# A change to a kernel

A Trainium2 kernel in raw Bass. Each change is traced through the code before it is run; then its result is given, and at the end why.

## The inputs

From the reference program:

~~~python
D_MODEL = 1024
BATCH = 1
SEQ = 512
DEPTH = 2
GRID_W = 64
CTX_LEN = 256
BRANCH = 256
MIX_WIDTH = 4 * BRANCH
CONV_K = 3
ATT_HEADS = 4
ATT_KV_HEADS = 2
HEAD_DIM = 64
ROPE_THETA = 10000.0
Q_BLOCK = 128
HG_HEADS = 4
HG_DK = BRANCH // HG_HEADS
HG_DV = BRANCH // HG_HEADS
HG_CHUNK = 64
FN_GROUPS = 4
FN_DIM = BRANCH // FN_GROUPS
EPS = 1e-6
IN_SPLITS = (256, 256, 256, 256,
             256, 128, 128, 256,
             256, 256, 256, 256, 256,
             256, 256)
IN_COLS = 3584
DEPTH_2 = 1
MEM_LEN = 256
ATTN_HEADS = 8
ATTN_KV_HEADS = 2
ATTN_HEAD_DIM = 64
ATTN_GROUP = ATTN_HEADS // ATTN_KV_HEADS
WINDOW = 128
ATTN_BLOCK = 128
DN_HEADS = 4
DN_HEAD_K = 128
DN_HEAD_V = 128
DN_CONV = 5
DN_CHUNK = 64
N_DIRS = 2
CROSS_HEADS = 4
CROSS_HEAD_DIM = D_MODEL // CROSS_HEADS
D_FF = -(-8 * D_MODEL // (3 * 256)) * 256
ATTN_WIDTH = ATTN_HEADS * ATTN_HEAD_DIM
DN_WIDTH = DN_HEADS * DN_HEAD_V
MIX_WIDTH_2 = ATTN_WIDTH + DN_WIDTH
_drawn_inputs = setup_inputs
def setup_inputs(seed=0):
    out = dict(first_inputs(seed))
    for name, value in second_inputs(seed + 1).items():
        if name != "x":
            out[name + "_2"] = value
    return out
def setup_inputs(seed=0):
    import zlib
    import numpy as np
    out = dict(_drawn_inputs(seed))
    spreads = {}
    factors = {'ctx': 6.41,
     'q_norm_g': 8.0,
     'k_norm_g': 8.0,
     'hgrn_lb': 4.22,
     'hgrn_norm_g': 2.711,
     'g_dn_out_2': 4.08,
     'attn_sink_2': 41.129,
     'g_mix_post_2': 3.407,
     'g_cross_pre_2': 4.478,
     'g_mem_2': 2.889,
     'g_cross_post_2': 12.92,
     'g_ffn_pre_2': 10.842,
     'g_ffn_post_2': 22.671}
    for name, (base, spread) in spreads.items():
        noise = np.random.default_rng([zlib.crc32(name.encode()), seed]).standard_normal(out[name].shape)
        drawn = base * np.exp(spread * noise) if base else spread * noise
        out[name] = __import__('jax').numpy.asarray(drawn.astype(out[name].dtype))
    for name, factor in factors.items():
        out[name] = (out[name] * factor).astype(out[name].dtype)
    return out
~~~

## The kernel

This version passes the check below. Parts that the changes do not touch are left out, as marked.

~~~python
from contextlib import ExitStack
import numpy as np
import concourse.bass as bass
from concourse import mybir
F32 = mybir.dt.float32
F32R = mybir.dt.float32r
I32 = mybir.dt.int32
ALU = mybir.AluOpType
ACT = mybir.ActivationFunctionType
AX = mybir.AxisListType
P = 128
D = 1024
# ... lines 13 to 15 left out
CH = 128
NCH, NLAT = TOK // CH, LAT // CH
EPS = 1e-6
DEPTH = 2
HD = 64
RING = 5
CHUNK = KT * P
HG_LEVELS = 6
# ... lines 24 to 31 left out
N_MOD = 3 * KT
MOD_FIRST = 2 * KT
N_GATE = N_MOD - MOD_FIRST
FOURIER_CHUNKS = {0: NLAT // 2 + 1, 1: NLAT // 2}
def chunk_plan():
    at, plan = 0, {}
# ... lines 38 to 63 left out
    at, out = 0, {}
# ... lines 65 to 68 left out
CONST_COLS, N_CONST = table([("ident", P), ("ones", P), ("pick", 2), ("pad", 62), ("ones_head", P), ("rot_pair", P), ("cos", LAT), ("sin", LAT),
# ... lines 70 to 80 left out
    at, plan = 0, {}
# ... lines 82 to 92 left out
def build(nc, tokens, mem, positions, weights, const_d, const2_d, par_d, out):
    with ExitStack() as ctx:
        def sb(name, shape, dt=F32):
            return ctx.enter_context(nc.sbuf_tensor(name, shape, dt))
        def sem(name):
            return ctx.enter_context(nc.semaphore(name))
# ... lines 99 to 118 left out
        wide_ps = ctx.enter_context(nc.psum_tensor("wide_ps", [P, 2, 1024], F32))
        pair_ps = ctx.enter_context(nc.psum_tensor("pair_ps", [P, 1024], F32))
        duo_ps = ctx.enter_context(nc.psum_tensor("duo_ps", [P, 1024], F32))
        xn_t = xn[:, :].rearrange("p (k t) -> p k t", k=KT)
        cst = {n: const[:, a:b] for n, (a, b) in CONST_COLS.items()}
# ... lines 124 to 127 left out
        row_max, neg_max, row_sum, row_inv = (small[:, 168 + 8 * n:176 + 8 * n] for n in range(4))
# ... lines 129 to 151 left out
        dve_chain, act_chain, pool_chain = sem("dve_chain"), sem("act_chain"), sem("pool_chain")
# ... lines 153 to 171 left out
        at_s, at_max, at_exp, at_p, at_pt_ps, at_pt, at_o_ps, at_out = (
            sem(n) for n in ("at_s", "at_max", "at_exp", "at_p", "at_pt_ps", "at_pt", "at_o_ps", "at_out"))
# ... lines 174 to 197 left out
        def keys_of(c):
            return (0, TOK) if c < NLAT else (LAT, TOK)
        ATT0 = {0: 0, 1: len(att_pairs(0))}
        ATT_TURNS = [3 if c < NLAT else 1 for ly in range(DEPTH) for _, c in att_pairs(ly)]
        TURN0 = [sum(ATT_TURNS[0:p]) for p in range(len(ATT_TURNS) + 1)]
        level_count = lambda ly, j, l, d: ((2 * ly + j) * HG_LEVELS + l) * 2 + d + 1
        qk_square, qk_root, qk_turned = root, qe_2[:, :], state_flat
        SILU_TILES = list(HQ) + [t + j for t in (HZ, AZ, FZ, CZ) for j in range(2)]
        def qk_tiles(ly):
            return [(AQ, width(ly, AQ)), (AQ + 1, width(ly, AQ)), (AK, TOK)]
        def hg_order(d):
# ... lines 209 to 214 stand in the diff
        ft_buf = xn[:, 2 * TOK:2 * TOK + 12 * 2 * P].rearrange("p (t f) -> p t f", f=2 * P)
        def ft_groups(ly):
            return [(s, j, 2 * g) for s in (0, 1)[:2 - ly] for j in range(2) for g in range((NLAT, 2)[s] // 2)]
        ft_units = lambda ly: [(s, j) for s in (0, 1)[:2 - ly] for j in range(2)]
        FT_GROUP0 = {0: 0, 1: len(ft_groups(0))}
        ft_group_count = lambda s, j: (2, 4, 5, 6)[2 * s + j]
        ft_bank = lambda s, j: (duo_ps, pair_ps)[s][:, 512 * j:512 * j + 512]
        ft_group_bank = lambda g: (pair_ps[:, :], wide_ps[:, 1, :])[g % 4 // 2][:, 512 * (g % 2):512 * (g % 2) + 512]
# ... lines 223 to 226 left out
        mod_ps = [duo_ps[:, 512 + 2 * N_MOD * ly:512 + 2 * N_MOD * (ly + 1)] for ly in range(DEPTH)]
        def mod_row_ps(ly, b):
            if ly == 0 and b < 4:
                return wide_ps[:, b % 2, 0:2 * P]
            if ly == 0 and b < KT:
                return pair_ps[:, 512 * (b % 2):512 * (b % 2) + 2 * P]
            return duo_ps[:, 768:1024]
        first_mod_ps = lambda b: duo_ps[:, 512 * (1 - b % 2):512 * (1 - b % 2) + 2 * MOD_FIRST]
# ... lines 235 to 262 left out
        tile_2 = place(22 * LAT).rearrange("p (n t) -> p n t", t=LAT)
# ... lines 264 to 310 left out
        row_max2, neg_max2, row_sum2, row_inv2, sink_e = (small[:, 212 + 4 * n:216 + 4 * n] for n in range(5))
# ... lines 312 to 359 left out
        WIN = [(i, c) for i in range(4) for c in range(NLAT)]
        win_bank = lambda n, r: wide_ps[:, n % 2, 512 * r:512 * r + 512]
        win_turned = pair_ps[:, :].rearrange("p (r t) -> p r t", r=2)
        win_stat = lambda v, n: v[:, 2 * (n % 2):2 * (n % 2) + 2]
        CROSS = [(hd, c) for hd in range(4) for c in range(NLAT)]
        def window_keys(c):
            a, b = max(c - 1, 0), min(c + 2, NLAT)
            return a * P, b * P, (a - c + 1) * P, (b - c + 1) * P
# ... lines 368 to 374 left out
        w_s, w_max, w_exp, w_p, w_pt_ps, w_pt, w_o_ps, w_out_s = (
            sem(n) for n in ("w_s", "w_max", "w_exp", "w_p", "w_pt_ps", "w_pt", "w_o_ps", "w_out"))
# ... lines 377 to 395 left out
        def _(sp):
# ... lines 397 to 412 left out
            with sp.Fori(0, turns) as turn:
                for s in range(RING):
                    sp.wait_ge(chunk_used, turn * RING + (lead - RING + s + 1))
                    sp.dma_start(ring[:, s, :], weights[turn * RING + (lead + s)]).then_inc(landed[s], 16)
# ... lines 417 to 425 left out
        def _(pool):
            def link(ins):
                pool_count[0] += 1
                ins.then_inc(pool_chain, 1)
                pool.wait_ge(pool_chain, pool_count[0])
# ... lines 431 to 449 left out
            def split_mix(ly):
# ... lines 451 to 456 left out
                pool.wait_ge(at_out, ATT0[ly] + len(att_pairs(ly)) // 2)
# ... lines 458 to 506 left out
            for n, c in enumerate(DN_CHUNKS):
                for d in range(2):
                    qk = dn_qk(dn_unit(d, chunk_at(d, c)))
                    pool.tensor_tensor(qk, qk, cst2[f"tri{d}"].unsqueeze(1).broadcast_to([P, 4, CH]), ALU.mult).then_inc(dn_qk_ready, 1)
# ... lines 511 to 520 left out
            pool.wait_ge(w_out_s, len(WIN))
# ... lines 522 to 535 left out
        def _(act):
            act_count = [0]
            def link(ins):
                act_count[0] += 1
                ins.then_inc(act_chain, 1)
                act.wait_ge(act_chain, act_count[0])
# ... lines 542 to 549 left out
            def inverse_root(dst, src, scale, done):
                logs_and_exps()
                link(act.activation(dst, src, ACT.Ln, bias=eps[:, 0:1], scale=scale))
                act.activation(dst, dst, ACT.Exp, scale=-0.5).then_inc(done, 1)
# ... lines 554 to 577 left out
            def evacuate(stage, tile, chunks, w, dst, func=ACT.Copy, rows=P, bank=None, at=0):
# ... lines 579 to 583 left out
                act.activation(dst, wide_ps[0:rows, g % 2 if bank is None else bank, at:at + w], func).then_inc(evacuated, 1)
# ... lines 585 to 606 left out
            def modulate(ly):
                for k in range(KT):
                    act.wait_ge(mod_ready, (2 * (k + 1), 2 * KT + 2)[ly])
                    act.wait_ge(scaled, 8 * ly + k + 1)
                    for s, (a, b) in enumerate(pieces(TOK)):
                        act.activation(xn_t[:, k, a:b], xn_t[:, k, a:b], ACT.Identity, bias=mod[:, ly, k, s:s + 1],
                                       scale=mod_scale[:, ly, k, s:s + 1]).then_inc(xn_ready, 1)
# ... lines 614 to 618 left out
            def lower_bounds():
                act.wait_ge(lb_ready, 1)
                act.activation(lb, lb_e, other(ACT.Sigmoid)).then_inc(lb_ready, 1)
                act.activation(lb_rest, lb_e, other(ACT.Sigmoid), scale=-1.0).then_inc(lb_ready, 1)
            def gates(ly, j, d):
                f, k, one = hg_f(d), hg_k(j, d), slice(2 * d + j, 2 * d + j + 1)
                ins = act.activation(f, k, other(ACT.Sigmoid))
                if ly == 0:
                    act.activation(k, k, ACT.Sigmoid, scale=-1.0).then_inc(hg_gate, 1)
# ... lines 628 to 631 left out
                act.activation(k, k, ACT.Copy, scale=lb_rest[:, one]).then_inc(hg_gate, 1)
# ... lines 633 to 660 left out
            def values_by_token(ly, j):
# ... lines 662 to 664 left out
                act.activation(hg_v, duo_ps[:, 0:TOK].rearrange("p (c f) -> p c f", c=NCH), ACT.Copy).then_inc(vt_ready, 1)
# ... lines 666 to 695 left out
            def attention_exps(ly, n):
                p, (a, b) = ATT0[ly] + n, keys_of(att_pairs(ly)[n][1])
                for r in range(2):
                    m = 2 * p + r
                    act.wait_ge(at_max, m + 1)
                    act.activation(pair_probs(p)[:, r * (b - a):(r + 1) * (b - a)], wide_ps[:, r, a:b], ACT.Exp,
                                   bias=neg_max[:, m % 4:m % 4 + 1], scale=HD ** -0.5,
                                   accum_out=row_sum[:, m % 4:m % 4 + 1]).then_inc(at_exp, 1)
            def attention(ly):
                act.wait_ge(vt_ps, 3 * ly + 3)
                act.activation(v_tok, pair_ps[:, 0:TOK].rearrange("p (c f) -> p c f", c=NCH), ACT.Copy).then_inc(vt_ready, 1)
# ... lines 707 to 723 stand in the diff
                if p >= 2:
                    act.wait_ge(at_o_ps, p - 1)
                act.activation(pair_probs_t(p)[:, 512 * q:512 * q + 512], turn_bank(g), ACT.Copy).then_inc(at_pt, 1)
            def fourier_copy(ly, g):
                act.wait_ge(ft_a_ps, FT_GROUP0[ly] + g + 1)
# ... lines 729 to 733 left out
            def output(ly):
                act.wait_ge(mod_ready, 2 * KT + 3)
                for n in range(KT):
# ... lines 737 to 753 left out
                    for s, (a, b) in enumerate(pieces(w)):
                        ins = act.activation(resid[:, n % 2, a:b], wide_ps[:, g % 2, a:b], ACT.Copy,
                                             scale=mod[:, ly, 2 * KT + n, s:s + 1])
# ... lines 757 to 860 left out
            def first_gate_steps():
                act.wait_ge(gate_step, G_SUM)
                logs_and_exps()
                act.activation(beta, ab[:, :, 8:16], ACT.Exp, scale=-1.0).then_inc(gate_step, 1)
                link(act.activation(g_soft, g_tok, ACT.Abs))
                link(act.activation(g_soft, g_soft, ACT.Exp, scale=-1.0))
                act.activation(g_soft, g_soft, ACT.Ln, bias=1.0).then_inc(gate_step, 1)
                act.activation(a_exp, prm["a_log"], ACT.Exp).then_inc(gate_step, 1)
            weight_leads("proj_2", 1)
            evacuate("ab_2", 0, PLAN["ab_2"] + 1, LAT, ab_rows, rows=32)
            for t in range(22):
# ... lines 872 to 875 left out
                if t == CUM_TILE + 1:
                    act.wait_ge(gate_step, G_CUM)
                    logs_and_exps()
                    act.activation(g_exp, g_neg, ACT.Exp, scale=-1.0).then_inc(gate_step, 1)
# ... lines 880 to 882 left out
                if 0 <= q < 12:
                    act.wait_ge(cv_sum, q + 1)
                    act.activation(tile_2[:, DQ2 + q, :], conv_y[q % 2], other(ACT.Silu)).then_inc(cv_ready, 1)
                n = t - DQ2 - 3
                if 0 <= n < 8:
# ... lines 888 to 890 left out
                    act.activation(l2_square[:, n % 2, :], tile_2[:, DQ2 + n, :], ACT.Square).then_inc(l2_sq, 1)
# ... lines 892 to 898 left out
            act.activation(v_tok[:, 0:NLAT, :], duo_ps[:, 0:LAT].rearrange("p (c f) -> p c f", c=NLAT), ACT.Copy).then_inc(v2_ready, 1)
            def window_transposed(n):
                a, b, _, _ = window_keys(WIN[n][1])
                act.wait_ge(w_pt_ps, n + 1)
                if n >= 2:
                    act.wait_ge(w_o_ps, n - 1)
                act.activation(probs_t(n)[:, 0:2 * (b - a)].rearrange("p (r t) -> p r t", r=2), win_turned[:, :, 0:b - a],
                               ACT.Copy).then_inc(w_pt, 1)
            for n in range(len(WIN) + 2):
# ... lines 908 to 911 left out
                a, b, _, _ = window_keys(WIN[n][1])
                act.wait_ge(w_max, n + 1)
                for r in range(2):
                    p = probs(n)[:, r * (b - a):(r + 1) * (b - a)]
                    one = slice(2 * (n % 2) + r, 2 * (n % 2) + r + 1)
                    act.activation(p, p, ACT.Exp, bias=neg_max2[:, one], accum_out=row_sum2[:, one]).then_inc(w_exp, 1)
                act.activation(win_stat(sink_e, n), win_stat(sink_e, n), ACT.Exp).then_inc(w_exp, 1)
# ... lines 919 to 924 left out
            for n, c in enumerate(DN_CHUNKS):
                for d in range(2):
# ... lines 927 to 936 left out
                    if c != chunk_at(d, 0):
                        if d and n >= 2:
                            act.wait_ge(dn_qg, DN_GROWN[n - 2])
                        act.activation(q_grow(0, c) if d == 0 else dn_grow(n), ps, ACT.Exp).then_inc(dn_grown, 1)
                    act.activation(s_decay[:, c, 4 * d:4 * d + 4], ps[:, :, last], ACT.Exp).then_inc(dn_g_used, 1)
                    act.wait_ge(act_chain, done)
                    act.activation(e, e, ACT.Exp, scale=-1.0).then_inc(dn_e_ready, 1)
# ... lines 944 to 951 left out
            for v in (tri_across, tri_straight):
                act.activation(v, zero[:, 0:1].broadcast_to([P, 2048]), ACT.Copy).then_inc(tri_placed, 1)
            for n in range(2):
                act.wait_ge(dn_p_ps, n + 1)
                act.activation(dn_corner(n), dn_bank(6 + n), ACT.Copy, scale=-1.0).then_inc(dn_p, 1)
# ... lines 957 to 985 left out
            def gained_leads(n, gain, before, stage):
                weight_leads(stage, 2)
                for k in range(KT):
                    act.wait_ge(x_ready, before + k + 1)
                    act.activation(as_r(lead_tile(k)[:, 0:LAT]), x_2[:, k, :], ACT.Copy, scale=prm[gain][:, k:k + 1]).then_inc(norm_lead, 1)
# ... lines 991 to 996 left out
            for m in range(len(CROSS) + 2):
# ... lines 998 to 1002 left out
                if m < len(CROSS):
                    one = slice(m % 4, m % 4 + 1)
# ... lines 1005 to 1007 left out
                    act.activation(probs(m)[:, 0:CTX], quad(m)[:, 0:CTX], ACT.Exp, bias=neg_max2[:, one],
                                   scale=256 ** -0.5, accum_out=row_sum2[:, one]).then_inc(c_exp, 1)
            closed("co", N_CROSS_POST, 1, "gu")
            gained_leads(N_FFN_PRE, "g_ffn_pre", KT, "gu")
            for t in range(44):
                if t:
                    leads_after("gu", t, "down")
                if t % 2 == 0:
                    act.wait_ge(evacuated, EVAC["gu"] + t + 1)
                    act.activation(tile_2[:, t // 2, :], tile_2[:, t // 2, :], other(ACT.Silu)).then_inc(ffn_gate, 1)
# ... lines 1018 to 1025 left out
            for i, (a, b) in enumerate(TOKEN_HALVES):
                act.wait_ge(last_half, i + 1)
                act.activation(y_2[:, KT - 1, a:b], wide_ps[:, g % 2, 512 * i:512 * i + b - a], ACT.Copy).then_inc(evacuated, 1)
# ... lines 1029 to 1035 left out
        def _(dve):
            dve_count = [0]
            def link(ins):
                dve_count[0] += 1
                ins.then_inc(dve_chain, 1)
                dve.wait_ge(dve_chain, dve_count[0])
            def modulation(ly):
                dve.wait_ge(mod_turned, len(MOD_BLOCKS))
                bias = prm["b_mod"][:, ly * N_MOD:(ly + 1) * N_MOD].unsqueeze(2).broadcast_to([P, N_MOD, 2])
                dve.tensor_tensor(mod[:, ly], mod_ps[ly].rearrange("p (n s) -> p n s", s=2), bias, ALU.add).then_inc(mod_ready, 1)
# ... lines 1046 to 1049 left out
            def first_modulation(b):
                dve.wait_ge(mod_turned, b + 1)
                bias = prm["b_mod"][:, b:b + KT + 1:KT].unsqueeze(2).broadcast_to([P, 2, 2])
                dve.tensor_tensor(mod[:, 0, b:b + KT + 1:KT], first_mod_ps(b).rearrange("p (n s) -> p n s", s=2)[:, b:b + KT + 1:KT], bias, ALU.add).then_inc(mod_ready, 1)
                dve.wait_ge(mod_ready, 2 * b + 1)
                dve.scalar_tensor_tensor(out=mod_scale[:, 0, b], in0=mod[:, 0, KT + b], scalar=1.0,
                                         in1=prm["norm_g"][:, b:b + 1].broadcast_to([P, 2]), op0=ALU.add, op1=ALU.mult).then_inc(mod_ready, 1)
            def first_gates():
                dve.wait_ge(mod_turned, len(MOD_BLOCKS))
                bias = prm["b_mod"][:, MOD_FIRST:N_MOD].unsqueeze(2).broadcast_to([P, N_GATE, 2])
# ... lines 1060 to 1081 left out
            def level(ly, j, l):
                w, b = width(ly, HQ[0]), 1 << l
                cols = 32 * len(chunk_list(ly))
                for d in range(2):
# ... lines 1086 to 1107 left out
                    dve.tensor_tensor(k, k, first(f, mine).broadcast_to([P, TOK // (2 * b), b]), ALU.mult).then_inc(lev_ready, 1)
# ... lines 1109 to 1125 left out
            def diagonal(ly, j):
# ... lines 1127 to 1129 left out
                dve.tensor_tensor(v, duo_ps[:, 0:w], v, ALU.mult).then_inc(hg_t, 1)
            def hgrn_out(ly, j):
# ... lines 1132 to 1135 left out
                o = proj[:, HI[j], 0:w].rearrange("p (c a t) -> p c a t", a=2, t=HD)
                ps = pair_ps[:, :].rearrange("p (a x) -> p a x", a=2)[:, :, 0:w // 2].rearrange("p a (c t) -> p c a t", t=HD)
# ... lines 1138 to 1147 left out
            def queries_keys(ly):
                for n, (t, w) in enumerate(qk_tiles(ly)):
# ... lines 1150 to 1155 left out
                    link(dve.tensor_tensor(qk_turned[:, 0:LAT], duo_ps[:, 0:LAT], cst["sin"], ALU.mult))
                    link(dve.tensor_tensor(x[:, 0:LAT], x[:, 0:LAT], cst["cos"], ALU.mult))
                    dve.tensor_tensor(x[:, 0:LAT], x[:, 0:LAT], qk_turned[:, 0:LAT], ALU.add).then_inc(qk_ready, 1)
            def attention_max(ly, n):
                p, (a, b) = ATT0[ly] + n, keys_of(att_pairs(ly)[n][1])
                for r in range(2):
                    m = 2 * p + r
                    one = slice(m % 4, m % 4 + 1)
                    dve.wait_ge(at_s, p + 1)
                    link(dve.tensor_reduce(row_max[:, one], wide_ps[:, r, a:b], AX.X, ALU.max))
                    dve.tensor_scalar(neg_max[:, one], row_max[:, one], -HD ** -0.5, None, ALU.mult).then_inc(at_max, 1)
            def attention(ly):
                pairs = att_pairs(ly)
# ... lines 1169 to 1182 stand in the diff
                        fourier_gate(ly, *ft_units(ly)[n - 1])
                    if n >= 3:
# ... lines 1185 to 1191 stand in the diff
                dve.wait_ge(ft_free, 4 * ly + 2 * s + j + 1)
                dve.tensor_tensor(fz, ft_sums(s, j), fz, ALU.mult).then_inc(ft_out, 1)
            def fourier(ly):
                for s, j in ft_units(ly):
                    h, y, t = ft_half(s), ft_bank(s, j), ft_sums(s, j)
                    back = bass.AP(tensor=t.tensor, offset=t.offset + 2 * h - 1, ap=[t.ap[0], [-1, h - 1]])
# ... lines 1198 to 1249 left out
            for ly in range(DEPTH):
# ... lines 1251 to 1289 left out
                dve.wait_ge(at_out, ATT0[ly] + len(att_pairs(ly)))
# ... lines 1291 to 1308 left out
            def half_turn():
# ... lines 1310 to 1312 left out
                turn = 2 * np.pi
# ... lines 1314 to 1358 left out
            dve.tensor_tensor(g_tok, ab[:, :, 0:8], prm["dt_bias"].unsqueeze(1).broadcast_to([P, NLAT, 8]), ALU.add).then_inc(gate_step, 1)
            dve.wait_ge(rope_table, 1)
            for n in range(5):
# ... lines 1362 to 1369 left out
                if n == 2:
                    dve.wait_ge(gate_step, G_CUM_PS)
                    for d in range(2):
                        dve.tensor_scalar(g_neg[:, :, 4 * d:4 * d + 4], duo_ps[:, 16 * d:16 * d + 16].rearrange("p (c n) -> p c n", c=NLAT),
# ... lines 1374 to 1377 left out
            for q in range(12):
                x, y = tile_2[:, DQ2 + q, :], conv_y[q % 2]
# ... lines 1380 to 1396 left out
            for n in range(len(WIN) + 4):
                if n < len(WIN):
                    i, c = WIN[n]
                    a, b, ma, mb = window_keys(c)
# ... lines 1401 to 1403 left out
                    for r in range(2):
                        one = slice(2 * (n % 2) + r, 2 * (n % 2) + r + 1)
                        link(dve.tensor_tensor_reduce(probs(n)[:, r * (b - a):(r + 1) * (b - a)], win_bank(n, r)[:, 0:b - a],
                                                      cst2["window"][:, ma:mb], HD ** -0.5, sinks[:, i, r:r + 1], ALU.add, ALU.max,
                                                      row_max2[:, one]))
                    link(dve.tensor_scalar(win_stat(neg_max2, n), win_stat(row_max2, n), -1.0, None, ALU.mult))
# ... lines 1410 to 1428 stand in the diff
                for d in range(2):
                    u = dn_unit(d, chunk_at(d, c))
                    last = CH - 1 if d == 0 else 0
                    kk, kq, e = by_head(dn_bank(2 + n % 2)), by_head(dn_bank(4 + n % 2)), dn_e(n, d)
                    dve.wait_ge(dn_kq_ps, n + 1)
                    dve.wait_ge(dn_e_ready, 2 * n + d + 1)
# ... lines 1435 to 1444 left out
            def squares_solved():
                dve.wait_ge(tri_placed, TRI_COPIED)
                dve.wait_ge(tri_turned, TRI_TURNED)
                link(dve.tensor_tensor(tri_pack, tri_pack, cst2["strict"].unsqueeze(1).broadcast_to([P, SQ, SQ]), ALU.mult))
                link(dve.transpose(tri_solve, tri_pack.rearrange("p m c -> p c m")))
                link(dve.memset(o_flat[:, 1024:2048:SQ + 1], 1.0))
                for j in range(1, SQ - 1):
# ... lines 1452 to 1454 left out
                    link(dve.tensor_tensor(tmp, tri_solve[:, j, j + 1:SQ].unsqueeze(1).broadcast_to([P, j, left]),
                                           tri_solve[:, 0:j, j:j + 1].broadcast_to([P, j, left]), ALU.mult))
                    link(dve.tensor_tensor(rows, rows, tmp, ALU.add))
                for n, (to, frm) in enumerate(((tri_across, tri_solve.rearrange("p c r -> p r c")), (tri_straight, tri_solve))):
                    dve.wait_ge(tri_placed, TRI_COPIED + n + 1)
                    for g, run in enumerate(SQUARE):
                        at = SQ * (g % 2)
                        dve.transpose(to[run].rearrange("p (m t) -> p t m", t=HD)[:, at:at + SQ, :], frm[run]).then_inc(tri_turned, 1)
            def half_masked(p):
                d = p % 2
                mask = cst2[f"inv{d}"].unsqueeze(1).broadcast_to([P, 8, HD])
                to_8 = lambda v: v.rearrange("p (n t) -> p n t", t=HD)
# ... lines 1467 to 1587 left out
            for m in range(len(CROSS) + 4):
                if m < len(CROSS):
                    one = slice(m % 4, m % 4 + 1)
                    dve.wait_ge(c_s, m + 1)
                    link(dve.tensor_reduce(row_max2[:, one], quad(m)[:, 0:CTX], AX.X, ALU.max))
                    dve.tensor_scalar(neg_max2[:, one], row_max2[:, one], -256 ** -0.5, None, ALU.mult).then_inc(c_max, 1)
                if 1 <= m <= len(CROSS):
                    n = m - 1
                    one = slice(n % 4, n % 4 + 1)
                    dve.wait_ge(c_exp, n + 1)
                    link(dve.reciprocal(row_inv2[:, one], row_sum2[:, one]))
                    dve.tensor_scalar(probs(n)[:, 0:CTX], probs(n)[:, 0:CTX], row_inv2[:, one], None, ALU.mult).then_inc(c_p, 1)
                if m >= 4:
# ... lines 1601 to 1603 left out
                    dve.tensor_copy(o_c[:, 2 * hd:2 * hd + 2, c * CH:(c + 1) * CH],
                                    duo_ps[:, 512 * (n % 2):512 * (n % 2) + 256].rearrange("p (e t) -> p e t", e=2)).then_inc(c_out, 1)
# ... lines 1606 to 1608 left out
            for t in range(22):
# ... lines 1610 to 1615 left out
                dve.tensor_tensor(tile_2[:, t, :], tile_2[:, t, :], up_2[t % 2], ALU.mult).then_inc(ffn_ready, 1)
# ... lines 1617 to 1629 left out
        def _(pe):
# ... lines 1631 to 1699 left out
            def last_close(half):
# ... lines 1701 to 1705 left out
                pe.matmul(ps, cst["ones"], squares(N_FFN_POST)[:, 1, a:b], start=False, stop=True).then_inc(sq_used, 1)
# ... lines 1707 to 1810 left out
            def scores(ly, j, l, d):
# ... lines 1812 to 1821 left out
                for c in chunk_list(ly):
                    for a, tokens_half in enumerate(HALF):
                        for r, rows in enumerate(HALF):
                            last = pe.matmul(score_bank(d, r)[tokens_half, 32 * c:32 * c + 32], hg_k(j, d)[rows, chunk_cols(c, a)],
                                             halves(hg_q(d)[rows, chunk_cols(c, a)], 1 << l)[:, :, 1 - d, :], start=True, stop=True,
                                             skip_group_check=True)
# ... lines 1828 to 1837 left out
            def carried(ly, j):
# ... lines 1839 to 1847 left out
                for a in range(2):
                    last = pe.matmul(out_bank(a)[:, 0:64], zero[0:1, :], cst["cos"][0:1, 0:64], start=False, stop=True,
                                     skip_group_check=True)
# ... lines 1851 to 1903 left out
            def query_key_sums(ly, tile):
# ... lines 1905 to 1907 left out
                if 1 <= n <= 3:
# ... lines 1909 to 1911 left out
                        pe.wait_ge(qk_ready, m)
                    pe.matmul(duo_ps[:, 0:LAT], cst["rot_pair"], proj[:, qk_tiles(ly)[n - 1][0], 0:LAT], start=True, stop=True).then_inc(qk_rot, 1)
                if n <= 2:
                    t, w = qk_tiles(ly)[n]
                    m = 3 * ly + n
                    pe.wait_ge(qk_sq, m + 1)
# ... lines 1918 to 1923 stand in the diff
                    for r in range(2):
                        rows = slice(64 * r, 64 * r + 64)
                        last = pe.matmul(wide_ps[:, r, a:b], proj[rows, AQ + i, c * CH:(c + 1) * CH],
                                         proj[rows, AK, a:b], start=True, stop=True)
# ... lines 1928 to 1935 stand in the diff
                    if n == 1:
                        pe.wait_ge(ft_free, (4, 6)[ly])
# ... lines 1938 to 1957 stand in the diff
                                last = pe.matmul(duo_ps[64 * r:64 * r + 64, 512 * (p % 2):512 * (p % 2) + CH],
                                                 v_tok[:, a // P + t, 64 * r:64 * r + 64], pair_probs_t(p - 2)[:, at:at + P],
                                                 start=t == 0, stop=t == (b - a) // P - 1, skip_group_check=True)
                        last.then_inc(at_o_ps, 1)
            def fourier(ly):
                chunk = PLAN[f"dft{ly}"]
                first = FT_GROUP0[ly]
                for g, (s, j, t0) in enumerate(ft_groups(ly)):
# ... lines 1966 to 1968 left out
                    for e in range(2):
                        last = pe.matmul(ft_group_bank(g)[:, 2 * P * e:2 * P * e + 2 * P],
                                         proj[:, FU + j, lo + (t0 + e) * P:lo + (t0 + e + 1) * P], cst["dft_ch"], start=True, stop=True)
# ... lines 1972 to 1974 left out
                for s in (0, 1)[:2 - ly]:
                    n_t, h = (NLAT, 2)[s], ft_half(s)
                    for j in range(2):
                        pe.wait_ge(ft_a, first + ft_group_count(s, j))
                        for tt in range(n_t):
# ... lines 1980 to 1982 left out
                            pe.matmul(ft_bank(s, j)[:, 0:h + 1], a[:, 0:P], wt[:, base:base + h + 1], start=tt == 0, stop=False,
                                      skip_group_check=True)
                            last = pe.matmul(ft_bank(s, j)[:, h + 1:2 * h], a[:, P:2 * P], wt[:, base + h + 1:base + 2 * h], start=False,
                                             stop=tt == n_t - 1, skip_group_check=True)
# ... lines 1987 to 1994 left out
                        else:
                            pe.matmul(ft_bank(s, j)[:, 0:64], zero[0:1, :], cst["cos"][0:1, 0:64], start=False, stop=True,
                                      skip_group_check=True).then_inc(ft_y_ps, 1)
# ... lines 1998 to 2111 left out
            for t in range(22):
# ... lines 2113 to 2124 left out
                if 0 <= n < 5:
# ... lines 2126 to 2130 left out
                    pe.matmul(pair_ps[:, 512 * (n % 2):512 * (n % 2) + LAT], cst2["rot_half"], tile_2[:, n, :], start=True,
                              stop=True).then_inc(rp_rot, 1)
                n = t - 11
                if 0 <= n < 8:
# ... lines 2135 to 2139 left out
                    pe.matmul(pair_ps[:, 512 * (n % 2):512 * (n % 2) + LAT], cst["ones"], l2_square[:, n % 2, :], start=True,
# ... lines 2141 to 2146 left out
            for c in range(NLAT):
                last = pe.transpose(duo_ps[:, c * CH:(c + 1) * CH], tile_2[:, AV2, c * CH:(c + 1) * CH], cst["ident"])
# ... lines 2149 to 2151 left out
            for n in range(len(WIN) + 3):
                if n < len(WIN):
                    i, c = WIN[n]
                    a, b, _, _ = window_keys(c)
                    if n >= 2:
                        pe.wait_ge(w_max, n - 1)
                    for r in range(2):
                        rows = slice(64 * r, 64 * r + 64)
                        last = pe.matmul(win_bank(n, r)[:, 0:b - a], tile_2[rows, i, c * CH:(c + 1) * CH], tile_2[rows, AK2, a:b],
                                         start=True, stop=True)
                    last.then_inc(w_s, 1)
# ... lines 2163 to 2169 stand in the diff
                        for t in range((b - a) // P):
                            at = r * (b - a) + t * P
                            last = pe.transpose(win_turned[:, r, t * P:(t + 1) * P], probs(m)[:, at:at + P], cst["ident"])
                    last.then_inc(w_pt_ps, 1)
                if n >= 3:
                    m = n - 3
                    i, c = WIN[m]
                    a, b, _, _ = window_keys(c)
# ... lines 2178 to 2183 stand in the diff
                            last = pe.matmul(duo_ps[64 * r:64 * r + 64, 512 * (m % 2):512 * (m % 2) + CH],
                                             v_tok[:, a // P + t, 64 * r:64 * r + 64], probs_t(m)[:, at:at + P],
                                             start=t == 0, stop=t == (b - a) // P - 1, skip_group_check=True)
                    last.then_inc(w_o_ps, 1)
            def four(out_ap, lhs, rhs, **flags):
# ... lines 2189 to 2191 left out
            pe.wait_ge(w_out_s, len(WIN))
            pe.wait_ge(l2_ready, 8)
            pe.wait_ge(gate_step, G_DONE)
            for n, c in enumerate(DN_CHUNKS):
                run = slice(c * CH, (c + 1) * CH)
                wide = lambda v: v.broadcast_to([P, P])
# ... lines 2198 to 2203 left out
                four(by_head(dn_bank(2 + n % 2)), lambda hd: tile_2[:, DK2 + hd, run], lambda hd: tile_2[:, DK2 + hd, run])
                four(by_head(dn_bank(4 + n % 2)), lambda hd: tile_2[:, DK2 + hd, run], lambda hd: tile_2[:, DQ2 + hd, run]).then_inc(dn_kq_ps, 1)
                if n:
                    pe.wait_ge(dn_tok, n)
                for hd in range(4):
                    pe.transpose(by_head(dn_bank(6))[:, hd, :], tile_2[:, DK2 + hd, run], cst["ident"])
                for hd in range(4):
                    last = pe.transpose(by_head(dn_bank(7))[:, hd, :], tile_2[:, DV2 + hd, run], cst["ident"])
                last.then_inc(dn_tok_ps, 1)
            def half_products(p):
# ... lines 2214 to 2218 left out
                for m in range(8):
                    for rows in HALF:
                        last = pe.matmul(dn_bank(p % 2)[rows, HD * m:HD * m + HD], dn_lower(2 * p + m // 4)[rows, m % 4, rows],
                                         dn_inv_t(p)[rows, HD * m:HD * m + HD], start=True, stop=True, skip_group_check=True)
                last.then_inc(dn_y_ps, 1)
            def inverse_products(p):
# ... lines 2225 to 2231 left out
                for m in range(8):
# ... lines 2233 to 2236 left out
                    for rows in HALF:
                        last = pe.matmul(halves(dn_bank(4 + p % 2)[rows, at], SQ)[:, :, 1 - side, :], dn_half(p)[rows, at],
                                         halves(dn_inv(p)[rows, at], SQ)[:, :, 1 - side, :], start=True, stop=True,
                                         skip_group_check=True)
# ... lines 2241 to 2262 left out
            for s in range(NLAT):
                at = [chunk_at(d, s) for d in range(2)]
                run = [slice(c * CH, (c + 1) * CH) for c in at]
                if s:
                    for d in range(2):
                        pe.wait_ge(dn_s, 2 * s + d - 1)
                        four(by_head(dn_bank(d)), lambda hd: tile_2[:, DK2 + hd, run[d]], lambda hd: s_dn[:, d, hd, :]).then_inc(dn_ks_ps, 1)
                    pe.wait_ge(dn_qg, DN_GROWN[NLAT - 1])
                    for d in range(2):
                        pe.wait_ge(dn_o, 2 * s + d - 1)
                        for hd in range(4):
                            pe.matmul(by_head(dn_bank(6 + d))[:, hd, :], s_dn[:, d, hd, :], q_grow(d, at[d])[:, hd, :], start=hd == 0, stop=False,
                                      skip_group_check=True)
# ... lines 2276 to 2289 left out
                for d in range(2):
                    u = dn_unit(d, s)
                    pe.wait_ge(dn_v, 2 * s + d + 1)
                    for hd in range(4):
                        last = pe.matmul(by_head(dn_bank(6 + d))[:, hd, :], dn_vn(d)[:, hd, :], dn_qk(u)[:, hd, :], start=s == 0, stop=True,
                                         skip_group_check=True)
# ... lines 2296 to 2413 left out
def level_masks(back):
    t = np.arange(HD)
    one = np.concatenate([half_mask(1 << l, back)[0:HD, 0:HD][:, ((t >> l) & 1) == (0 if back else 1)] for l in range(HG_LEVELS)], 1)
# ... lines 2417 to 2423 left out
def constants():
# ... lines 2425 to 2432 left out
    pairs = [(64 * h + 2 * i, 64 * h + 2 * i + 1) for h in range(2) for i in range(32)]
# ... lines 2434 to 2456 left out
    for ly in range(DEPTH):
# ... lines 2458 to 2510 left out
~~~

## The check

Each version is built for the chip and then run in the instruction-level simulator with its race detector on. The run must end, and the outputs must be finite and agree with the reference within bounds. A version can fail by a data race, a semaphore race, a deadlock, NaN or inf, wrong values, a read of memory that it has not written, or a refusal by the build. The simulator fills memory that was never written with NaN and refuses most reads of bytes that still belong to an earlier tile. The race detector takes semaphore waits and drains, with what follows from them, as order. Queue order serves between TensorE's matmuls and transposes, except in the row-tile case below; on another engine it does not order a compute instruction's write after an earlier compute instruction's read, whatever the distance. It also counts as data races, when nothing orders them, two engines on one PSUM bank and 32-partition quadrant, reads included; two matmuls from different row tiles of one tiling mode into one bank and quadrant; and two Pool instructions in which different Q7 cores both read or both write the same 16 partitions, the cores being counted from each operand's start partition. A wait on an engine's compute instruction covers its earlier compute instructions. Most reads of SBUF or PSUM bytes last written under another tensor's name are refused, padding included.

## Change 1, to the kernel above

~~~diff
--- before.py
+++ after.py
@@ -209,6 +209,8 @@
             return list(range(2 * NCH))[::-1] if d else [8, 9, 10, 11, 0, 1, 2, 3, 4, 5, 6, 7]
         pair_probs = lambda p: xn[:, 2 * TOK * (p % 2):2 * TOK * (p % 2) + 2 * TOK]
         pair_probs_t = lambda p: work[:, 2 * (p % 2):2 * (p % 2) + 2].rearrange("p n t -> p (n t)")
+        inverse_rows = lambda p: duo_ps[:, 512 * (p % 2) + CH:512 * (p % 2) + 2 * CH]
+        pair_stat = lambda v, n: v[:, 2 * n:2 * n + 2]
         turn_bank = lambda g: pair_ps[:, 512 * (g % 2):512 * (g % 2) + 512]
         probs = lambda m: xn[:, TOK * (m % 3):TOK * (m % 3) + TOK]
         probs_t = lambda m: xn[:, TOK * (3 + m % 2):TOK * (4 + m % 2)]
@@ -707,17 +709,12 @@
                 pairs = att_pairs(ly)
                 for n in range(1, len(pairs) + 1):
                     p = ATT0[ly] + n
-                    turned_copy(p - 1, 0)
-                    for r in range(2):
-                        if n < len(pairs):
-                            a, b = keys_of(pairs[n][1])
-                            m = 2 * p + r
-                            act.wait_ge(at_max, m + 1)
-                            act.activation(pair_probs(p)[:, r * (b - a):(r + 1) * (b - a)], wide_ps[:, r, a:b], ACT.Exp,
-                                           bias=neg_max[:, m % 4:m % 4 + 1], scale=HD ** -0.5,
-                                           accum_out=row_sum[:, m % 4:m % 4 + 1]).then_inc(at_exp, 1)
-                        if r + 1 < ATT_TURNS[p - 1]:
-                            turned_copy(p - 1, r + 1)
+                    for q in range(min(2, ATT_TURNS[p - 1])):
+                        turned_copy(p - 1, q)
+                    if n < len(pairs):
+                        attention_exps(ly, n)
+                    if ATT_TURNS[p - 1] == 3:
+                        turned_copy(p - 1, 2)
             def turned_copy(p, q):
                 g = TURN0[p] + q
                 act.wait_ge(at_pt_ps, g + 1)
@@ -1169,14 +1166,8 @@
                 for n in range(1, len(pairs) + 3):
                     p = ATT0[ly] + n
                     if n <= len(pairs):
-                        a, b = keys_of(pairs[n - 1][1])
-                        for r in range(2):
-                            m = 2 * p - 2 + r
-                            one = slice(m % 4, m % 4 + 1)
-                            prob = pair_probs(p - 1)[:, r * (b - a):(r + 1) * (b - a)]
-                            dve.wait_ge(at_exp, m + 1)
-                            link(dve.reciprocal(row_inv[:, one], row_sum[:, one]))
-                            dve.tensor_scalar(prob, prob, row_inv[:, one], None, ALU.mult).then_inc(at_p, 1)
+                        dve.wait_ge(at_exp, 2 * p)
+                        dve.reciprocal(pair_stat(row_inv, (p - 1) % 4), pair_stat(row_sum, (p - 1) % 2)).then_inc(at_p, 1)
                     if n < len(pairs):
                         attention_max(ly, n)
                     if n <= len(ft_units(ly)):
@@ -1185,7 +1176,8 @@
                         i, c = pairs[n - 3]
                         az = proj[:, AZ + i, c * CH:(c + 1) * CH]
                         dve.wait_ge(at_o_ps, p - 2)
-                        dve.tensor_tensor(az, duo_ps[:, 512 * ((p - 3) % 2):512 * ((p - 3) % 2) + CH], az, ALU.mult).then_inc(at_out, 1)
+                        link(dve.tensor_tensor(az, duo_ps[:, 512 * ((p - 3) % 2):512 * ((p - 3) % 2) + CH], az, ALU.mult))
+                        dve.tensor_tensor(az, inverse_rows(p - 3), az, ALU.mult).then_inc(at_out, 1)
             def fourier_gate(ly, s, j):
                 a, b = ((0, LAT), (LAT, TOK))[s]
                 fz = proj[:, FZ + j, a:b]
@@ -1410,19 +1402,18 @@
                     dve.tensor_tensor(win_stat(sink_e, n), win_stat(neg_max2, n), sinks[:, i, :], ALU.add).then_inc(w_max, 1)
                 if 1 <= n <= len(WIN):
                     m = n - 1
-                    a, b, _, _ = window_keys(WIN[m][1])
                     dve.wait_ge(w_exp, 3 * m + 3)
                     link(dve.tensor_tensor(win_stat(row_sum2, m), win_stat(row_sum2, m), win_stat(sink_e, m), ALU.add))
-                    link(dve.reciprocal(win_stat(row_inv2, m), win_stat(row_sum2, m)))
-                    for r in range(2):
-                        one = slice(2 * (m % 2) + r, 2 * (m % 2) + r + 1)
-                        p = probs(m)[:, r * (b - a):(r + 1) * (b - a)]
-                        dve.tensor_scalar(p, p, row_inv2[:, one], None, ALU.mult).then_inc(w_p, 1)
+                    if m >= 4:
+                        dve.wait_ge(w_o_ps, m - 3)
+                    dve.reciprocal(pair_stat(row_inv, m % 4), win_stat(row_sum2, m)).then_inc(w_p, 1)
                 if n >= 4:
                     m = n - 4
                     i, c = WIN[m]
                     dve.wait_ge(w_o_ps, m + 1)
-                    dve.tensor_copy(tile_2[:, i, c * CH:(c + 1) * CH], duo_ps[:, 512 * (m % 2):512 * (m % 2) + CH]).then_inc(w_out_s, 1)
+                    o = tile_2[:, i, c * CH:(c + 1) * CH]
+                    link(dve.tensor_copy(o, duo_ps[:, 512 * (m % 2):512 * (m % 2) + CH]))
+                    dve.tensor_tensor(o, inverse_rows(m), o, ALU.mult).then_inc(w_out_s, 1)
             def heads(v):
                 return v.unsqueeze(2).broadcast_to([P, 4, CH])
             def lower_and_products(n, c):
@@ -1918,6 +1909,11 @@
                     for a, b in pieces(w):
                         last = pe.matmul(pair_ps[:, a:b], cst["ones_head"], qk_square[:, a:b], start=True, stop=True)
                     last.then_inc(qk_ms, 1)
+            def rows_reciprocal(p):
+                for r in range(2):
+                    at = 2 * (p % 4) + r
+                    pe.matmul(inverse_rows(p)[64 * r:64 * r + 64], row_inv[:, at:at + 1].broadcast_to([P, HD]), cst["ident"], start=True, stop=True,
+                              skip_group_check=True)
             def attention_scores(ly, n):
                 i, c = att_pairs(ly)[n]
                 for a, b in ([(0, LAT)] if c < NLAT else []) + [(LAT, TOK)]:
@@ -1928,8 +1924,20 @@
                 last.then_inc(at_s, 1)
             def attention(ly):
                 pairs = att_pairs(ly)
+                def turn(p, q):
+                    g = TURN0[p] + q
+                    pe.wait_ge(at_exp, 2 * p + 1 if q == 0 and ATT_TURNS[p] == 3 else 2 * p + 2)
+                    if g >= 2:
+                        pe.wait_ge(at_pt, g - 1)
+                    for t in range(4):
+                        last = pe.transpose(turn_bank(g)[:, t * P:(t + 1) * P],
+                                            pair_probs(p)[:, 512 * q + t * P:512 * q + (t + 1) * P], cst["ident"])
+                    last.then_inc(at_pt_ps, 1)
                 for n in range(1, len(pairs) + 2):
                     p = ATT0[ly] + n
+                    ahead = 1 < n <= len(pairs) and ATT_TURNS[p - 1] == 3
+                    if ahead:
+                        turn(p - 1, 0)
                     if n < len(pairs):
                         pe.wait_ge(at_exp, 2 * p)
                         attention_scores(ly, n)
@@ -1938,20 +1946,15 @@
                         by_token(proj[:, AV, :], pair_ps, vt_ps)
                         pe.wait_ge(vt_ready, 3 * ly + 3)
                     if n <= len(pairs):
-                        for q in range(ATT_TURNS[p - 1]):
-                            g = TURN0[p - 1] + q
-                            pe.wait_ge(at_p, 2 * p - 1 if q == 0 and ATT_TURNS[p - 1] == 3 else 2 * p)
-                            if g >= 2:
-                                pe.wait_ge(at_pt, g - 1)
-                            for t in range(4):
-                                last = pe.transpose(turn_bank(g)[:, t * P:(t + 1) * P],
-                                                    pair_probs(p - 1)[:, 512 * q + t * P:512 * q + (t + 1) * P], cst["ident"])
-                            last.then_inc(at_pt_ps, 1)
+                        for q in range(ahead, ATT_TURNS[p - 1]):
+                            turn(p - 1, q)
                     if n >= 2:
                         a, b = keys_of(pairs[n - 2][1])
                         pe.wait_ge(at_pt, TURN0[p - 1])
                         if n >= 4:
                             pe.wait_ge(at_out, p - 3)
+                        pe.wait_ge(at_p, p - 1)
+                        rows_reciprocal(p - 2)
                         for t in range((b - a) // P):
                             for r in range(2):
                                 at = r * (b - a) + t * P
@@ -2163,7 +2166,7 @@
                 if 2 <= n <= len(WIN) + 1:
                     m = n - 2
                     a, b, _, _ = window_keys(WIN[m][1])
-                    pe.wait_ge(w_p, 2 * m + 2)
+                    pe.wait_ge(w_exp, 3 * m + 2)
                     if m:
                         pe.wait_ge(w_pt, m)
                     for r in range(2):
@@ -2178,6 +2181,8 @@
                     pe.wait_ge(w_pt, m + 1)
                     if m >= 2:
                         pe.wait_ge(w_out_s, m - 1)
+                    pe.wait_ge(w_p, m + 1)
+                    rows_reciprocal(m)
                     for t in range((b - a) // P):
                         for r in range(2):
                             at = r * (b - a) + t * P
~~~

### Trace

1. Hunks in order.
 - New views: `inverse_rows` (`duo_ps` columns 128:256 of bank p%2) and `pair_stat` (two columns).
 - ACT attention: turns 0 and 1 are copied, then both exps, then turn 2.
 - DVE attention: per-row normalisation is removed, one two-column `reciprocal` raises `at_p` once per pair, and the output takes two multiplies.
 - DVE windows: the same pattern, with `w_p` once per window, `row_inv` slot m%4 and a `w_o_ps` wait.
 - PE: new `rows_reciprocal`; `turn` waits on `at_exp`, with turn 0 issued ahead of the next scores; `at_p` now stands before the output.
 - PE windows: transposes wait on `w_exp` 3m+2, and `w_p` m+1 stands before the output.

2. Views. `row_inv` is `small[:, 192:200]`, eight columns, so four slots of two fit. ACT writes `row_sum` column m%4 with m = 2p+r, which is 2*(p%2)+r, and `pair_stat(row_sum, (p - 1) % 2)` names those columns for pair p-1. PE reads `at = 2 * (p % 4) + r`, the slot written for its pair. Both columns are written by one reciprocal before any read.

3. Is the new matmul right? Stationary is `row_inv[:, at:at+1]` broadcast to [128, 64], moving is `ident` [128, 128], so out[m, t] = sum over k of row_inv[k]·ident[k, t] = row_inv[t]. It fills partitions 64r to 64r+63 with head r's reciprocal per query, matching the layout of the output [feature, token]. The multiply commutes with the sum over keys, and exps are at most about 1, so values stay finite. A step-0 stationary is an ordinary element step; K is 128, so no row tiles arise. The arithmetic is sound.

4. Do the output's `start` flags destroy the reciprocals in the same bank? The Trainium skill's PSUM page says a first matmul clears bits, not data, over bank × written quadrants. The reciprocal groups are single matmuls, finished before the output's t = 0. The output writes columns 0:128, the reciprocals stay in 128:256, and r = 0 and r = 1 occupy different quadrants. The data survives, and DVE reads it only after `at_o_ps`.

5. Reuse of `duo_ps`. For n >= 4, PE waits `at_out` p-3 before `rows_reciprocal(p - 2)`; this covers pair p-4, the earlier user of that bank, and `at_out` now rides on the second multiply. For n = 2, 3 the `at_p` wait covers DVE's earlier reads of `duo_ps`. DVE reads bank (p-3)%2 while PE fills bank (p-2)%2, so there is no bank conflict.

6. Reuse of `row_inv`. At DVE trip n, pair p-1 overwrites the slot of pair p-5. Trip n-1 waited `at_o_ps` p-3, which covers pair p-4 and all before it. For p = 5: pair 4 overwrites slot 0 and trip 4 had waited `at_o_ps` 2, covering pair 0. Across the layers, the final trip waits for the last pair. The unlinked reciprocal is followed by linked operations before its slot comes round, so DVE's own write order closes too.

7. `row_sum`: exps of pair p overwrite pair p-2's slot. ACT waits `at_max` 2p+1, raised in DVE trip n, after the reciprocals of pairs p-1 and p-2. Ordered without the old link.

8. `pair_probs`: exps of pair p overwrite pair p-2's columns. ACT has already passed `turned_copy(p - 1, 0)`, waiting on a PE transpose issued after all of pair p-2's transposes. For the read side, turn 0 of a three-turn pair needs columns 0:512, inside r = 0 (768 wide), and waits `at_exp` 2p+1; turn 1 spans both rows and waits 2p+2. The concurrent r = 1 exp writes columns 768:1536, disjoint from turn 0.

9. Can the reordered pipeline lock up? Trip 2 of a layer with base 0: PE turn(1,0) waits `at_exp` 3, from ACT trip 1; then `at_exp` 4, scores of pair 2, then turns (1,1) and (1,2). Turn (1,2) has g = 5, needing `at_pt` 4, the copy of (1,0), which ACT makes first. ACT copies (1,0), (1,1), then waits `at_max` 5; DVE trip 2 raises it after `at_s` 3, which PE already gave. PE output of pair 0 waits `at_pt` 3 and `at_p` 1, both earlier. In a middle trip, the copy of pair p-1 needs `at_o_ps` p-2, given at the end of PE trip n-1, whose `at_out` p-4 comes from DVE trip n-2. One-turn pairs give `ahead` false, with PE scores before the only turn. In the last trips no scores are issued and `ahead` is false past the end. No cycle appears.

10. Ahead turn and `pair_ps`: at n = 1 `ahead` is false, so values by token occupy `pair_ps` before any turn and `vt_ready` is waited. Later turns wait `at_pt` g-1, freeing bank g%2. Closed.

11. Windows, data. PE transposes window m after `w_exp` 3m+2; each window raises three in ACT order, so both exps are done and only the sink remains. DVE writes `probs(n)` over slot n-3: its scores of window n follow the transposes of n-3 (PE trip n-1) on PE, so the wait for those scores, in the omitted lines, would cover that read.

12. Windows, statistics. ACT's exps of m+2 overwrite `row_sum2` slot m%2 after `w_max` m+3, raised in DVE trip m+2, later than the reciprocal of m in trip m+1. The sum is linked before the reciprocal reads it. `row_inv` slot m%4: for m = 4 the wait is `w_o_ps` 1, covering window 0. At m < 4 the old readers are attention pairs, closed by `at_out` on DVE.

13. Windows, progress and PSUM. Reciprocal m in DVE trip m+1 waits `w_o_ps` m-3, from PE trip m-1; that needs `w_out_s` m-5, from DVE trip m-2. PE output m in trip m+3 needs `w_p` m+1, from DVE trip m+1. For m = 15, the last, PE trip 18 and DVE trip 19 complete it. The bank of m is rewritten after `w_out_s` m-1, covering m-2. At m = 0, ACT's value copy from `duo_ps` precedes the ACT instruction behind `w_pt` 1.

14. Legality and totals: each new DVE multiply has one PSUM and one SBUF input, and the copy-then-multiply in place is linked. `at_out` and `w_out_s` still rise once per item, so the Pool wait of half the pairs holds. Waiters on `at_p` or `w_p` in omitted lines cannot be checked; the printed ones match the new counts.

15. Weighing: the riskiest new access is PE reading `row_inv` while DVE recycles slots; DVE's `dve.wait_ge(at_o_ps, p - 2)` one trip earlier and `dve.wait_ge(w_o_ps, m - 3)` close it. No printed line leads to a failure, so the forecast is a pass.

Verdict before the run: it passes the check (chance of passing: 88 in 100).

### Result

The version passed the check. It also gave the right result on a Trainium2 chip.

## Why change 1 passed

A near version failed with a data race:

~~~text
PsumBankConflict: PSUM bank conflict (core 0): DVE READ(duo_ps) and the earlier PE WRITE(duo_ps) both use PSUM bank 6, partitions 0-31, and nothing orders them: the earlier instruction is PE instruction #2566 and engine DVE is only synchronized with PE instructions through #2557.
Prior Instruction I-9026 :  PE Matmult wait:S[at_p]>=3 out=[dt.float32@duo_ps_set+256:[[1024, 64], [1, 128]]] in=[dt.float32@const_sb_set:[[2240, 128], [1, 128]], dt.float32@small_set+192:[[520, 128], [0, 64]]] start_tensor_calc=True stop_tensor_calc=True tile_size=(128, 64) tile_position=(0, 0) 
[cut]
~~~

From that version to this one (the hunks that bear on the fault; 4 others are left out):

~~~diff
--- before.py
+++ after.py
@@ -210,5 +210,6 @@
         pair_probs = lambda p: xn[:, 2 * TOK * (p % 2):2 * TOK * (p % 2) + 2 * TOK]
         pair_probs_t = lambda p: work[:, 2 * (p % 2):2 * (p % 2) + 2].rearrange("p n t -> p (n t)")
-        inverse_rows = lambda p: duo_ps[:, 512 * (p % 2) + CH * (1 + p // 2 % 2):512 * (p % 2) + CH * (2 + p // 2 % 2)]
+        inverse_rows = lambda p: duo_ps[:, 512 * (p % 2) + CH:512 * (p % 2) + 2 * CH]
+        pair_stat = lambda v, n: v[:, 2 * n:2 * n + 2]
         turn_bank = lambda g: pair_ps[:, 512 * (g % 2):512 * (g % 2) + 512]
         probs = lambda m: xn[:, TOK * (m % 3):TOK * (m % 3) + TOK]
@@ -1910,8 +1910,8 @@
                         last = pe.matmul(pair_ps[:, a:b], cst["ones_head"], qk_square[:, a:b], start=True, stop=True)
                     last.then_inc(qk_ms, 1)
-            def rows_reciprocal(v, p):
+            def rows_reciprocal(p):
                 for r in range(2):
-                    at = 2 * (p % 2) + r
-                    pe.matmul(inverse_rows(p)[64 * r:64 * r + 64], v[:, at:at + 1].broadcast_to([P, HD]), cst["ident"], start=True, stop=True,
+                    at = 2 * (p % 4) + r
+                    pe.matmul(inverse_rows(p)[64 * r:64 * r + 64], row_inv[:, at:at + 1].broadcast_to([P, HD]), cst["ident"], start=True, stop=True,
                               skip_group_check=True)
             def attention_scores(ly, n):
@@ -1949,8 +1949,4 @@
                         for q in range(ahead, ATT_TURNS[p - 1]):
                             turn(p - 1, q)
-                        pe.wait_ge(at_p, p)
-                        if n >= 5:
-                            pe.wait_ge(at_out, p - 4)
-                        rows_reciprocal(row_inv, p - 1)
                     if n >= 2:
                         a, b = keys_of(pairs[n - 2][1])
@@ -1958,4 +1954,6 @@
                         if n >= 4:
                             pe.wait_ge(at_out, p - 3)
+                        pe.wait_ge(at_p, p - 1)
+                        rows_reciprocal(p - 2)
                         for t in range((b - a) // P):
                             for r in range(2):
~~~

The change could most easily have broken at the new PE write of the reciprocals into `duo_ps`, a bank that also holds the attention output DVE reads. In this version `rows_reciprocal(p - 2)` stands after `pe.wait_ge(at_out, p - 3)`. That wait says DVE has finished both reads of pair p-4, the previous user of bank p%2, since `at_out` now rides on the second multiply.

In the near version `rows_reciprocal(row_inv, p - 1)` ran one pair earlier, behind `pe.wait_ge(at_p, p)` and, only for n >= 5, `pe.wait_ge(at_out, p - 4)`; at n = 3, where the message falls, no `at_out` wait stands before it. The `at_out` wait covers pair p-5, the previous user of the same column slot, not pair p-3, whose output sits in the same bank at other columns. DVE then read pair p-3 with nothing ordering it against that write. The message fits: a PE write at `duo_ps_set+256` after `wait:S[at_p]>=3` (p = 3, pair 2, columns 256:384 of bank 0) against a DVE read of bank 6, partitions 0-31. The read is likely pair 0's output.

The rule is the skill's PSUM page: guard by bank and quadrant, not by address. With DVE's waits where they stand, holding `row_inv` back until the output needs more than the near version's two slots; `pair_stat(row_inv, (p - 1) % 4)` gives four.

The trace in hindsight. Steps 4 and 5 decided it: the reciprocals survive beside the output, and the bank is rewritten only after `at_out` p-3. Step 6's slot count also holds: pair 4 overwrites pair 0's slot after `at_o_ps` 1 at least (trip 4 waited 2).

Step 5's "DVE reads bank (p-3)%2 while PE fills bank (p-2)%2" is true of this version and is what the near one broke.

Step 12 is not false but thin: "closed by `at_out` on DVE" names a semaphore that DVE itself raises and, in `dve.wait_ge(at_out, ATT0[ly] + len(att_pairs(ly)))`, waits on; what orders PE's reads of `row_inv` is DVE's `at_o_ps` wait before each raise.

Step 11 rested on left-out lines for the score wait, and step 14 left other `at_p` and `w_p` waiters open. The pass settles both doubts for the simulator; the chip's right result is one observation.

To carry over. When a new matmul writes spare columns of a PSUM bank that another engine still reads, check its wait against the last reader of the whole bank and quadrant, not of those columns.
